# A change to a kernel

A Trainium2 kernel in raw Bass. Each change is traced through the code before it is run; then its result is given, and at the end why.

## The inputs

From the reference program:

~~~python
D_MODEL = 1024
BATCH = 1
SEQ = 512
DEPTH = 2
N_MIXERS = 2
RMS_EPS = 1e-6
NEG_INF = -1e30
A_HEADS = 16
A_KV_HEADS = 4
A_HEAD_DIM = D_MODEL // A_HEADS
A_WINDOW = 128
A_BLOCK = 128
A_IN = (A_HEADS + 2 * A_KV_HEADS) * A_HEAD_DIM
B_HEADS = 8
B_HEAD_DIM = D_MODEL // B_HEADS
B_CONV = 4
B_CHUNK = 64
B_IN = 4 * D_MODEL + 4 * B_HEADS
N_GROUPS = 4
EXPERTS_PER_GROUP = 8
N_EXPERTS = N_GROUPS * EXPERTS_PER_GROUP
TOP_K = 2
D_EXPERT = D_MODEL // 4
kernel_name = "hybrid_swa_gdn_hmoe_encoder"
_drawn_inputs = setup_inputs
def setup_inputs(seed: int = 0) -> dict:
    key = jax.random.key(seed)
    ks = jax.random.split(key, 24)
    n_a = (DEPTH + 1) // 2
    n_b = DEPTH // 2
    f32 = jnp.float32
    def nrm(k, shape, fan_in):
        return jax.random.normal(k, shape, f32) * fan_in ** -0.5
    def gain(k, shape):
        return 1.0 + 0.02 * jax.random.normal(k, shape, f32)
    dt = jnp.exp(jax.random.uniform(ks[12], (n_b, 2, B_HEADS), f32, math.log(1e-3), math.log(1e-1)))
    return {
        "x": jax.random.normal(ks[0], (BATCH, SEQ, D_MODEL), f32),
        "norm_mix": gain(ks[1], (DEPTH, D_MODEL)),
        "norm_ffn": gain(ks[2], (DEPTH, D_MODEL)),
        "attn_w_in": nrm(ks[3], (n_a, D_MODEL, A_IN), D_MODEL),
        "attn_q_gain": gain(ks[4], (n_a, A_HEAD_DIM)),
        "attn_k_gain": gain(ks[5], (n_a, A_HEAD_DIM)),
        "attn_sink": 0.5 * jax.random.normal(ks[6], (n_a, A_HEADS), f32),
        "attn_w_out": nrm(ks[7], (n_a, A_HEADS * A_HEAD_DIM, D_MODEL), A_HEADS * A_HEAD_DIM),
        "gdn_w_in": nrm(ks[8], (n_b, D_MODEL, B_IN), D_MODEL),
        "gdn_conv": nrm(ks[9], (n_b, B_CONV, 3 * D_MODEL), B_CONV),
        "gdn_a_log": jnp.log(jax.random.uniform(ks[10], (n_b, 2, B_HEADS), f32, 1.0, 16.0)),
        "gdn_dt_bias": dt + jnp.log(-jnp.expm1(-dt)),
        "gdn_o_gain": gain(ks[11], (n_b, B_HEAD_DIM)),
        "gdn_w_out": nrm(ks[13], (n_b, D_MODEL, D_MODEL), D_MODEL),
        "moe_w_group": nrm(ks[14], (DEPTH, D_MODEL, N_GROUPS), D_MODEL),
        "moe_b_group": 0.01 * jax.random.normal(ks[15], (DEPTH, N_GROUPS), f32),
        "moe_w_expert": nrm(ks[16], (DEPTH, D_MODEL, N_EXPERTS), D_MODEL),
        "moe_b_expert": 0.01 * jax.random.normal(ks[17], (DEPTH, N_EXPERTS), f32),
        "moe_w_gate": nrm(ks[18], (DEPTH, N_EXPERTS, D_MODEL, D_EXPERT), D_MODEL),
        "moe_w_up": nrm(ks[19], (DEPTH, N_EXPERTS, D_MODEL, D_EXPERT), D_MODEL),
        "moe_w_down": nrm(ks[20], (DEPTH, N_EXPERTS, D_EXPERT, D_MODEL), D_EXPERT),
    }
def setup_inputs(seed=0):
    import zlib
    import numpy as np
    out = dict(_drawn_inputs(seed))
    spreads = {}
    factors = {'attn_k_gain': 2.669, 'gdn_o_gain': 2.962, 'moe_b_group': 2.872, 'attn_sink': 3.303}
    for name, (base, spread) in spreads.items():
        noise = np.random.default_rng([zlib.crc32(name.encode()), seed]).standard_normal(out[name].shape)
        drawn = base * np.exp(spread * noise) if base else spread * noise
        out[name] = __import__('jax').numpy.asarray(drawn.astype(out[name].dtype))
    for name, factor in factors.items():
        out[name] = (out[name] * factor).astype(out[name].dtype)
    return out
~~~

## The kernel

This version passes the check below. Parts that the changes do not touch are left out, as marked.

~~~python
import numpy as np
import concourse.bass as bass
from concourse import mybir
from concourse.alu_op_type import AluOpType as ALU
from contextlib import ExitStack
F32 = mybir.dt.float32
F32R = mybir.dt.float32r
I32 = mybir.dt.int32
ACT = mybir.ActivationFunctionType
AX = mybir.AxisListType.X
P = 128
D = 1024
SEQ = 512
# ... lines 14 to 22 left out
B_HEADS, B_DK = 8, 128
# ... lines 24 to 38 left out
def build(nc, ap, out):
    ctx = ExitStack()
    with ctx:
# ... lines 42 to 91 left out
        Q_AT = 17408 - 4096
# ... lines 93 to 213 left out
            def step(self, ins):
                self.wait(self.mark(ins))
# ... lines 216 to 223 left out
        def norm_dve(dve, k, t):
# ... lines 225 to 227 left out
            dve.tensor_scalar(norm_s[:, 1, t:t + 1], norm_s[:, 0, t:t + 1], 1.0 / D, EPS,
                              ALU.mult, ALU.add).then_inc(ln["mean"], 1)
# ... lines 230 to 323 left out
        def route_dve(dve, l, t):
            dve.wait_ge(s["routed"], TT * l + t + 1)
            dve.tensor_tensor(logits[:, t, :], route_bank(t)[:, 0:GROUPS + EXPERTS], router_b[:, l, :], ALU.add
                              ).then_inc(s["logits"], 1)
        x_half = sem("x_half")
        def project_back_dve(dve, k, tpk):
            for half in range(2):
                for t in range(TT):
# ... lines 332 to 334 left out
                    dve.tensor_tensor(dst, dst, bank[u % 4][:, :], ALU.add).then_inc(x_half, 1)
# ... lines 336 to 373 left out
        wide = cut(Q_AT - 1024, 2, SEQ)
# ... lines 375 to 379 left out
        a.update(wide=a["roots"], inverted=a["sums"], spread=a["proj"], spread_kept=a["proj_free"], o_high=a["weights"], o_low=a["biased"])
# ... lines 381 to 488 left out
        def spread_pe(pe, hp):
            pe.wait_ge(a["wide"], WIDE + hp + 1)
# ... lines 491 to 495 left out
            for n in range(TT):
                last = pe.transpose(bank[7][:, n * P:(n + 1) * P], wide[:, hp % 2, n * P:(n + 1) * P], ident[:, :])
# ... lines 498 to 567 left out
        def attention_dve(dve, o):
            o.step(dve.scalar_tensor_tensor(out=dist, in0=dist, scalar=-1.0, in1=dist, op0=ALU.mult, op1=ALU.max))
            unit = 0
            def invert(hp):
# ... lines 572 to 574 left out
                o.step(dve.tensor_tensor(row_sum[:, 2, g], row_sum[:, 0, g], row_sum[:, 1, g], ALU.add))
# ... lines 576 to 581 left out
            def squares(i, t):
# ... lines 583 to 585 left out
                    o.wait(o.mark(dve.tensor_reduce(head_ss[:, u, 0, 0:heads],
                                      square[:, u % 2, 0:heads * A_DH].rearrange("p (h d) -> p h d", d=A_DH),
                                      AX, ALU.add)))
                    dve.tensor_scalar(head_ss[:, u, 1, 0:heads], head_ss[:, u, 0, 0:heads], 1.0 / A_DH, EPS,
                                      ALU.mult, ALU.add).then_inc(a["sums"], 1)
# ... lines 591 to 608 left out
            for G in range(UNITS_A // 4 + 3):
                for n in range(4):
                    u = 4 * G + n
                    if u < UNITS_A:
# ... lines 613 to 619 left out
                        dve.tensor_tensor_reduce(out=s_ring[:, u % SCORES, 0:w], in0=bank[u % 3][:, 0:w],
                                                 in1=bias_of(head)[:, at:at + w], scale=1.0, scalar=-3e38,
                                                 op0=ALU.add, op1=ALU.max,
# ... lines 623 to 639 left out
                if 4 * G < UNITS_A:
# ... lines 641 to 646 left out
                    if G % 2:
                        eight = slice(8 * hp, 8 * hp + 8)
                        dve.wait_ge(a["negmax"], G + 1)
                        dve.tensor_tensor(by_block(row_sum[:, 1, eight]), by_block(top[:, 1, eight]),
                                          sink[:, 2 * hp:2 * hp + 2].unsqueeze(1).to_broadcast([P, TT, 2]),
                                          ALU.add).then_inc(a["sink_less"], 1)
# ... lines 653 to 673 left out
        def attention_pool(pool):
# ... lines 675 to 679 left out
            def widen(hp):
# ... lines 681 to 684 left out
                pool.tensor_copy(wide[:, hp % 2, :].rearrange("p (u d) -> p u d", d=A_DH),
                                 row_sum[:, 2, g].unsqueeze(2).to_broadcast([P, 8, A_DH])).then_inc(a["wide"], 1)
            for u in range(8):
                root(u)
            for h in range(A_HEADS):
                if h >= 3:
                    pool.wait_ge(a["biased"], 8 * (h // 2 - 1) if h >= 4 else 1)
                pool.tensor_scalar(bias_of(h), dist, -slopes[h], 0.0, ALU.mult,
                                   ALU.add).then_inc(a["bias"], 1)
# ... lines 694 to 701 left out
        DIRS, LEVELS = 2, 7
# ... lines 703 to 734 left out
        def masks_dve(dve, o):
# ... lines 736 to 761 left out
            dve.tensor_scalar(move[:, 1:TOP], stay[:, 1:TOP], -1.0, 1.0, ALU.mult, ALU.add)
            o.step(dve.tensor_tensor(swap, swap, incl_s[:, 0, :], ALU.add))
# ... lines 764 to 1069 left out
        def moe_dve(dve, l, o):
# ... lines 1071 to 1084 left out
            o.step(dve.tensor_scalar(oh_g, oh_g, -1.0, -REPEL, ALU.add, ALU.mult))
            e4 = "p t (g e) -> p t g e"
            o.step(dve.tensor_tensor(masked[:, 0].rearrange(e4, g=GROUPS),
                                     logits[:, :, GROUPS:].rearrange(e4, g=GROUPS),
                                     oh_g.unsqueeze(3).to_broadcast([P, TT, GROUPS, PER_GROUP]), ALU.add))
            first_max(masked[:, 0], EXPERTS, 1, oh[:, 0])
            o.step(dve.scalar_tensor_tensor(out=masked[:, 1], in0=oh[:, 0], scalar=2 * REPEL, in1=masked[:, 0],
                                            op0=ALU.mult, op1=ALU.add))
            first_max(masked[:, 1], EXPERTS, 2, oh[:, 1])
            dve.tensor_tensor(oh_sum, oh[:, 0], oh[:, 1], ALU.add).then_inc(s["onehots"], 1)
# ... lines 1095 to 1105 left out
            o.step(dve.tensor_reduce(rank_f.rearrange("p k t -> p (k t)"), masked.rearrange("p k t e -> p (k t) e"),
                                     AX, ALU.add))
# ... lines 1108 to 1118 left out
            dve.tensor_tensor(picks[0], picks[0], picks[1], ALU.add).then_inc(pick["made"], 1)
# ... lines 1120 to 1122 left out
            for w in range(2):
                last = dve.tensor_scalar(idx_i[:, w, :], bank[2][:, w * EXPERTS:(w + 1) * EXPERTS],
                                         first_of[:, w:w + 1], None, ALU.add)
# ... lines 1126 to 1132 left out
            o.step(dve.tensor_reduce(pos_f.rearrange("p k t -> p (k t)"), masked.rearrange("p k t e -> p (k t) e"),
                                     AX, ALU.add))
            o.step(dve.tensor_tensor(pos_f, pos_f, rank_f, ALU.add))
# ... lines 1136 to 1138 left out
            o.step(dve.tensor_reduce(stat[:, 7, :], g_exp, AX, ALU.add))
            o.step(dve.tensor_scalar(stat[:, 8, :], stat[:, 6, :], 1.0, None, ALU.add))
# ... lines 1141 to 1157 left out
            def late(e, j, after):
                after(dma=2)
                dve.tensor_copy(idx_st[0:SLOTS, 0, :], late_f[0:SLOTS, :]).then_inc(late_step[l], 1)
                dve.tensor_scalar(idx_st[SLOTS:P, 0, :], late_f[SLOTS:P, :], 1.0, None, ALU.add
# ... lines 1162 to 1169 left out
        def combine_best(dve, t, o):
# ... lines 1171 to 1173 left out
            o.step(dve.scalar_tensor_tensor(out=x[:, t, :], in0=y_in[t][:, 0, :],
                                            scalar=stat[:, 10, t:t + 1], in1=x[:, t, :],
                                            op0=ALU.mult, op1=ALU.add))
        def combine_second(dve, t):
            dve.scalar_tensor_tensor(out=x[:, t, :], in0=y_in[t][:, 1, :],
                                     scalar=stat[:, 11, t:t + 1], in1=x[:, t, :],
                                     op0=ALU.mult, op1=ALU.add).then_inc(s["combined"], 1)
        def finish_dve(dve, o):
            dve.wait_ge(x_again, 16 * TT * 2)
            for k in range(2):
                for t in range(TT):
                    dve.wait_ge(y_sent[TT * k + t], Y_SENT[TT * k + t] + 16)
                    for c in (slice(0, D),) if (k, t) != (1, TT - 1) else (slice(0, HALF), slice(HALF, D)):
                        last = dve.scalar_tensor_tensor(out=x[:, t, c], in0=y_in[t][:, k, c],
                                                        scalar=stat[:, 10 + k, t:t + 1], in1=x[:, t, c],
                                                        op0=ALU.mult, op1=ALU.add)
# ... lines 1190 to 1265 left out
        small = {n: gl.take(TT, DIRS * B_HEADS) for n in
                 ("a", "e", "bias", "g", "gc", "tot", "eg", "lb", "dl", "kd")}
# ... lines 1268 to 1274 left out
        NB = DIRS * B_HEADS
        g = {n: sem("gdn_" + n) for n in (
            "split", "small", "act", "dve",
# ... lines 1278 to 1303 left out
        def col(name, c, hf, d):
            at = d * B_HEADS + hf * HH
            return small[name][:, c, at:at + HH].unsqueeze(2).to_broadcast([P, HH, P])
        def one(name, c, hf, d, h):
            at = d * B_HEADS + hf * HH + h
            return small[name][:, c, at:at + 1]
# ... lines 1310 to 1312 left out
            return b[:, 0:HH * HB].rearrange("p (h n) -> p h n", h=HH)
        def loads_gdn(sp):
            sp.dma_start(ab_w[:, :, :], rows(ap["gdn_w_in"][0])[:, :, 4 * D:]).then_inc(const_in, 16)
            sp.dma_start(g_rows[:, 0:NB], ap["gdn_a_log"].rearrange("a d h -> a (d h)").to_broadcast([P, NB])
                         ).then_inc(const_in, 16)
            sp.dma_start(g_rows[:, NB:2 * NB], ap["gdn_dt_bias"].rearrange("a d h -> a (d h)").to_broadcast([P, NB])
                         ).then_inc(const_in, 16)
            for h in range(B_HEADS):
                sp.dma_start(o_gain[h * P // B_HEADS:(h + 1) * P // B_HEADS, :],
                          ap["gdn_o_gain"].rearrange("a (q c) -> (a q) c", c=KC)).then_inc(const_in, 16)
            sp.dma_start(conv_rows[:, :], ap["gdn_conv"][0].rearrange("k (m p) -> (k m) p", p=P)
                         ).then_inc(const_in, 16)
        def units():
            for hf in range(HALVES):
                for w in range(3):
                    for h in range(HH):
                        yield 12 * hf + 4 * w + h, hf, w, h, (8 * hf + 4 * w + h if w < 2 else None)
        UNITS = list(units())
        QUARTERS = [(), (0, 1), (2, 3), ()]
        def unit_sum(pe, U, cols):
            n, h = GB + U // 4, U % 4
            for c in range(KC):
                if h == 0 and cols.start == 0:
                    split_done(pe, n, c)
                last = three(pe, bank[U % 4][:, cols], panel_parts(n, c, slice(h * P, (h + 1) * P)),
                             ht_parts(3, c, cols), c == 0, c == KC - 1)
            return last
        def first_unit_half(pe, U):
            unit_sum(pe, U, slice(0, SEQ // 2))
        def gdn_pe(pe):
            pe.wait_ge(const_in, GDN_CONSTS_IN)
            for t in range(TT):
                turned(pe, 3, t)
            pe.transpose(bank[5][:, 0:CONV * CHANNELS], conv_rows[:, :], ident[0:CONV * CHANNELS, 0:CONV * CHANNELS]
                         ).then_inc(g["small"], 1)
            for hf in range(HALVES):
                for U, _, w, h, V in UNITS[12 * hf:12 * hf + 12]:
                    if U >= 4:
                        pe.wait_ge(g["conv"], U - 3)
                    if h == 0 and w == 0 and hf:
                        pe.wait_ge(g["s"], 6)
                        pe.wait_ge(g["qc"], 6)
                        pe.wait_ge(g["o2"], 8)
                    unit_sum(pe, U, slice(0 if U >= 4 else SEQ // 2, SEQ)).then_inc(g["proj"], 1)
                    if U % 12 >= 1:
                        to_tokens_pe(pe, UNITS[U - 1])
                    if U % 12 >= 2:
                        to_channels_pe(pe, UNITS[U - 2])
                    if U == 0:
                        gates_pe(pe)
                    if U == 1:
                        gate_rows_pe(pe)
                    if U == 9:
                        decays_pe(pe)
                pe.wait_ge(g["kt"], 8 * (hf + 1))
                pe.wait_ge(g["dve"], 4)
                rows_pe(pe, 4 * hf, (6, 7))
                pe.wait_ge(g["conv"], 12 * hf + 11)
                prods_pe(pe, 4 * hf, (0, 2))
                pe.wait_ge(g["tok"], 12 * hf + 11)
                rows_pe(pe, 4 * hf + 1, (1, 4))
                to_tokens_pe(pe, UNITS[12 * hf + 11])
                pe.wait_ge(g["tok"], 12 * hf + 12)
                prods_pe(pe, 4 * hf + 1, (3, 5))
                pe.wait_ge(g["exps"], 8 * hf + 2)
                rows_pe(pe, 4 * hf + 2, (6, 7))
                inverse_pe(pe, 2 * hf)
                inverse_pe(pe, 2 * hf + 1)
                for n in range(TT):
                    scan_pe(pe, hf, n)
            pe.wait_ge(g["s"], 12)
            pe.wait_ge(g["qc"], 12)
            pe.wait_ge(g["o2"], 16)
            for half in range(2):
                for t in range(TT):
                    u, n = TT * half + t, GB + 6 + half
                    if u >= 4:
                        pe.wait_ge(g["zs"], u - 3)
                    for c in range(KC):
                        if t == 0:
                            split_done(pe, n, c)
                        last = three(pe, bank[u % 4][:, :], ht_parts(3, c, slice(t * P, (t + 1) * P)),
                                     panel_parts(n, c, slice(0, PANEL)), c == 0, c == KC - 1)
                    last.then_inc(g["zp"], 1)
                    if half and t:
                        pe.wait_ge(g["ready"], t)
                        turn_pe(pe, 4, t - 1)
        def gates_pe(pe):
            pe.wait_ge(g["split"], 2)
            for c in range(KC):
                last = three(pe, bank[7][0:4 * B_HEADS, :], (ab_parts[:, 0, c, :], ab_parts[:, 1, c, :]),
                             ht_parts(3, c, slice(0, SEQ)), c == 0, c == KC - 1)
            last.then_inc(g["small"], 1)
        def gate_rows_pe(pe):
            pe.wait_ge(g["dve"], 1)
            for t in range(TT):
                last = pe.transpose(bank[7][:, t * 32:(t + 1) * 32], ab_t[:, t * P:(t + 1) * P],
                                    ident[0:4 * B_HEADS, 0:4 * B_HEADS])
            last.then_inc(g["small"], 1)
        def decays_pe(pe):
            pe.wait_ge(g["dve"], 3)
            pe.wait_ge(g["kt"], 7)
            for t in range(TT):
                for d in range(DIRS):
                    at = t * NB + d * B_HEADS
                    pe.matmul(bank[6][:, at:at + B_HEADS], incl_of(1 - d),
                              small["g"][:, t, d * B_HEADS:(d + 1) * B_HEADS], start=True, stop=True)
                at = (TT + t) * NB
                last = pe.matmul(bank[6][:, at:at + NB], ones[:, :], small["g"][:, t, :], start=True, stop=True)
            last.then_inc(g["small"], 1)
        def to_tokens_pe(pe, unit):
            U = unit[0]
            pe.wait_ge(g["silu"], U + 1)
            if U >= 2:
                pe.wait_ge(g["tok"], U - 1)
            for t in range(TT):
                last = pe.transpose(bank[4 + U % 2][:, t * P:(t + 1) * P], silu_out[:, U % 2, t * P:(t + 1) * P],
                                    ident[:, :])
            last.then_inc(g["ta"], 1)
        def to_channels_pe(pe, unit):
            U, hf, w, h, V = unit
            if V is None:
                return
            pe.wait_ge(g["tok"], U + 1)
            if V >= 2:
                pe.wait_ge(g["kt"], V - 1)
            elif V == 1:
                pe.wait_ge(g["dve"], 2)
            src = k_tok[:, h] if w else q_tok[:, U % 2]
            for t in range(TT):
                last = pe.transpose(bank[6 + U % 2][:, t * P:(t + 1) * P], src[:, t, :], ident[:, :])
            last.then_inc(g["tc"], 1)
        def four(pe, b, lhs, rhs):
            for h in range(HH):
                last = pe.matmul(bank[b][:, h * P:(h + 1) * P], lhs(h), rhs(h), start=True, stop=True)
            return last
        def turn_four(pe, b, src):
            for h in range(HH):
                last = pe.transpose(bank[b][:, h * P:(h + 1) * P], src[:, h, :], ident[:, :])
            return last
        def cols(c):
            return slice(c * P, (c + 1) * P)
        def rows_pe(pe, n, banks):
            pe.wait_ge(g["gi"], n + 1)
            for d in range(DIRS):
                last = pe.matmul(bank[banks[d]][:, :], (below, upper[:, :])[d], flat(e_of(n)[d]),
                                 start=True, stop=True)
            last.then_inc(g["rows"], 1)
        def prods_pe(pe, n, banks):
            c = cols(chunk_of(n))
            four(pe, banks[0], lambda h: k_tr[:, h, c], lambda h: k_tr[:, h, c])
            four(pe, banks[1], lambda h: k_tr[:, h, c], lambda h: q_tr[:, h, c]).then_inc(g["prods"], 1)
        def by_side(pe, b, lhs, rhs, across=False):
            for h in range(HH):
                for i, side in enumerate(SIDES):
                    to = SIDES[1 - i] if across else side
# ... lines 1469 to 1572 left out
                    last_m(pe, p, slot)
        def scan_pe(pe, hf, n):
            if n == 0:
                pe.wait_ge(g["se"], 24 * hf + 24)
            else:
                for d in range(DIRS):
                    c = cols(chunk(n, d))
                    pe.wait_ge(g["s"], 6 * hf + 2 * (n - 1) + d + 1)
                    pe.wait_ge(g["o2"], 8 * hf + 2 * (n - 1) + d + 1)
                    four(pe, 4 * d, lambda h: k_tr[:, h, c], lambda h: state[:, d, h * P:(h + 1) * P]
                         ).then_inc(g["ks"], 1)
                for d in range(DIRS):
                    c = cols(chunk(n, d))
                    if n >= 2:
                        pe.wait_ge(g["qc"], 6 * hf + 2 * (n - 2) + d + 1)
                    four(pe, 4 * d + 1, lambda h: q_tr[:, h, c], lambda h: state[:, d, h * P:(h + 1) * P]
                         ).then_inc(g["qs"], 1)
            for d in range(DIRS):
                pe.wait_ge(g["xs"], 8 * hf + 2 * n + d + 1)
                if n:
                    pe.wait_ge(g["rr"], 6 * hf + 2 * (n - 1) + d + 1)
                four(pe, 4 * d + 2, lambda h: inverse_of(hf, d)[:, h, :],
                     lambda h: rhs_in[d][:, h, :] if n else v_tok2[:, h, chunk(n, d), :]).then_inc(g["ys"], 1)
            if n < TT - 1:
                for d in range(DIRS):
                    pe.wait_ge(g["kd"], 6 * hf + 2 * n + d + 1)
                    pe.wait_ge(g["yc"], 8 * hf + 2 * n + d + 1)
                    four(pe, 4 * d + 3, lambda h: k_decayed(hf, d)[:, h, :], lambda h: solved[d][:, h, :]
                         ).then_inc(g["su"], 1)
            for d in range(DIRS):
                pe.wait_ge(g["yc"], 8 * hf + 2 * n + d + 1)
                four(pe, 4 * d, lambda h: a_kept(hf, chunk(n, d), d)[:, h, :], lambda h: solved[d][:, h, :]
                     ).then_inc(g["av"], 1)
        def gdn_act(act):
            for hf in range(HALVES):
                for unit in UNITS[12 * hf:12 * hf + 12]:
                    U = unit[0]
                    split_high(act, GB + U // 4 + 1, QUARTERS[U % 4])
                    act.wait_ge(g["proj"], U + 1)
                    if U == 0:
                        act.wait_ge(g["taps"], TAPS + 1)
                    if U == 12:
                        act.wait_ge(g["av"], 8)
                    if U >= 2:
                        act.wait_ge(g["silu"], U - 1)
                    act.activation(conv_acc[:, U % 2, :], bank[U % 4][:, :], ACT.Copy, scale=tap(2, unit)
                                   ).then_inc(g["u"], 1)
                    if U % 12 >= 1:
                        square_act(act, UNITS[U - 1])
                    if U % 12 >= 2:
                        channels_act(act, UNITS[U - 2])
                    act.wait_ge(g["conv"], U + 1)
# ... lines 1625 to 1631 stand in the diff
                if hf == 0:
                    decays_act(act)
                sides_act(act, 4 * hf)
                act.wait_ge(g["a"], 4 * hf + 1)
                fill_units(act, 2 * hf)
                sides_act(act, 4 * hf + 1)
                exps_act(act, 4 * hf + 2, (6, 7))
                inverse_act(act, 2 * hf)
                inverse_act(act, 2 * hf + 1)
                for n in range(TT):
                    scan_act(act, hf, n)
            for half in range(2):
                for t in range(TT):
                    u = TT * half + t
                    act.wait_ge(g["zp"], u + 1)
                    act.activation(z_gate[:, t, half * PANEL:(half + 1) * PANEL], bank[u % 4][:, :], ACT.Silu
                                   ).then_inc(g["zs"], 1)
                    if half == 0:
                        if t >= 2:
                            act.wait_ge(g["oss"], OSS + t - 1)
                        act.wait_ge(g["o2"], 16)
                        act.activation(o_square[:, t % 2, :], hn[:, t, :], ACT.Square).then_inc(g["osq"], 1)
                        if t < 2:
                            split_high(act, GB + 7, (2 * t, 2 * t + 1))
                    else:
                        if t:
                            turn_act(act, 4, t - 1)
                        if t < 2:
                            split_gained_high(act, GB + 8, (2 * t, 2 * t + 1))
            turn_act(act, 4, TT - 1)
            split_gained_high(act, GB + 9)
        def gates_act(act):
            act.activation(g_rows[:, 0:NB], g_rows[:, 0:NB], ACT.Exp).then_inc(g["act"], 1)
            act.wait_ge(g["dve"], 2)
            act.activation(flat(small["e"]), flat(small["e"]), ACT.Exp)
            act.activation(flat(small["bias"]), flat(small["bias"]), ACT.Exp).then_inc(g["act"], 1)
            act.wait_ge(g["act"], 2)
            act.activation(flat(small["e"]), flat(small["e"]), ACT.Ln, bias=1.0)
            act.activation(flat(small["bias"]), flat(small["bias"]), ACT.Ln, bias=1.0).then_inc(g["act"], 1)
        def decays_act(act):
            act.wait_ge(g["dve"], 4)
            act.activation(flat(small["eg"]), flat(small["gc"]), ACT.Exp)
            act.activation(flat(small["dl"]), flat(small["tot"]), ACT.Exp)
            act.activation(flat(small["kd"]), flat(small["kd"]), ACT.Exp).then_inc(g["act"], 1)
        def tap(k, unit):
            U, hf, w, h, V = unit
            at = k * CHANNELS + w * B_HEADS + hf * HH + h
            return conv_w[:, at:at + 1]
        def square_act(act, unit):
            U, hf, w, h, V = unit
            if V is None:
                return
            act.wait_ge(g["ta"], U + 1)
            if V >= 1:
                act.wait_ge(g["ss"], V)
            act.activation(sq, bank[4 + U % 2][:, :], ACT.Square).then_inc(g["sq"], 1)
        def channels_act(act, unit):
            U, hf, w, h, V = unit
            if V is None:
                return
            act.wait_ge(g["tc"], V + 1)
            act.activation((k_tr if w else q_tr)[:, h, :], bank[6 + U % 2][:, :], ACT.Copy,
                           scale=1.0 if w else B_DK ** -0.5).then_inc(g["kt"], 1)
        def exps_act(act, n, banks):
            hf, c = n // 4, chunk_of(n)
            act.wait_ge(g["rows"], n + 1)
            for d in range(DIRS):
                for h in range(HH):
                    last = act.activation(e_of(n)[d][:, h, :], bank[banks[d]][:, h * P:(h + 1) * P], ACT.Exp,
                                          bias=one("lb", c, hf, d, h))
                last.then_inc(g["exps"], 1)
        def last_m_act(act, p, slot):
            n = 2 * p + slot
            act.wait_ge(g["t"], at_level(p, TOP, slot))
            act.copy(flat(m_kept(n // 4, chunk_of(n))), bank[3 * slot + 2][:, :]).then_inc(g["se"], 1)
        def sides_act(act, n):
            act.wait_ge(g["lt"], n + 1)
            for side in SIDES:
                last = act.copy(lt_side_of(n)[side, :, :], lt_of(n)[side, :, side])
            last.then_inc(g["lt_side"], 1)
        def fill_units(act, p):
            for slot in range(2):
                act.copy(st_of[p % 2][slot], by_head_side(unit))
                last = act.copy(r_of(p)[slot], by_head_side(unit))
            last.then_inc(g["act"], 1)
        def inverse_act(act, p):
            first = p % 2 == 0
            for l in range(1, LEVELS):
                for slot in range(2):
                    if l >= 2:
                        act.wait_ge(g["t"], at_level(p, l - 1, slot))
                        act.copy(flat(st_of[p % 2][slot]), bank[3 * slot + 2][:, 0:HH * HB]).then_inc(g["se"], 1)
                if l < TOP:
                    for slot in range(2):
                        act.wait_ge(g["r"], at_level(p, l, slot))
                        act.activation(flat(s_low[slot]), flat(r_of(p)[slot]), ACT.Copy,
                                       scale=move[:, l:l + 1]).then_inc(g["rb"], 1)
                    if first and l == 3:
                        fill_units(act, p + 1)
                    if first and l == 1:
                        exps_act(act, 2 * p + 3, (6, 7))
                    if l == 1 and not first:
                        for slot in range(2):
                            last_m_act(act, p - 1, slot)
                else:
                    for slot in range(2):
                        act.wait_ge(g["top"], 2 * p + slot + 1)
                        for side in SIDES:
                            last = act.copy(s_buf[slot][side, :, side], top_sum[slot][side, :, :])
                        last.then_inc(g["top_kept"], 1)
                if first and l >= 4 and l < LEVELS - 1:
                    sides_act(act, 2 * p + l - 2)
            if not first:
                for slot in range(2):
                    last_m_act(act, p, slot)
        def scan_act(act, hf, n):
            if n:
                for d in range(DIRS):
                    c = chunk(n, d)
                    act.wait_ge(g["qs"], 6 * hf + 2 * (n - 1) + d + 1)
                    if n == TT - 1:
                        act.wait_ge(g["qa"], 4 * hf + d + 1)
                    for h in range(HH):
                        head = hf * HH + h
                        dst = hn[:, c, head * P:(head + 1) * P] if n == 1 else q_part[d][:, h, :]
                        last = act.activation(dst, bank[4 * d + 1][:, h * P:(h + 1) * P], ACT.Copy,
                                              scale=one("eg", c, hf, d, h))
                    last.then_inc(g["qc"], 1)
            for d in range(DIRS):
                act.wait_ge(g["ys"], 8 * hf + 2 * n + d + 1)
                act.copy(flat(solved[d]), bank[4 * d + 2][:, :]).then_inc(g["yc"], 1)
        def gdn_pool(pool, o):
            for hf in range(HALVES):
                for U, _, w, h, V in UNITS[12 * hf:12 * hf + 12]:
                    split_low(pool, GB + U // 4 + 1, QUARTERS[U % 4])
                    if V is not None:
                        pool.wait_ge(g["ss"], V + 1)
                        o.step(pool.tensor_scalar(qk_ss[:, 1, V, :], qk_ss[:, 0, V, :], EPS, 0.0, ALU.add, ALU.add))
                        pool.tensor_tensor(qk_ss[:, 1, V, :], qk_ss[:, 1, V, :], mhalf[:, 0:TT], ALU.pow
                                           ).then_inc(g["rs"], 1)
                if hf == 0:
                    pool.wait_ge(g["dve"], 3)
                inverse_pool(pool, o, 2 * hf)
                inverse_pool(pool, o, 2 * hf + 1)
                for n in range(TT):
                    scan_pool(pool, hf, n)
            for t in range(TT):
                pool.wait_ge(g["oss"], OSS + t + 1)
                pool.tensor_tensor(o_ss[:, 2, t, :], o_ss[:, 1, t, :], mhalf[:, 0:B_HEADS], ALU.pow
                                   ).then_inc(g["ors"], 1)
        def triangle(pool, dst, src, d):
            return pool.affine_select(out=dst, in_=src, compare_op=ALU.is_ge, fill=0.0, base=0,
                                      pattern=[[0, HH], [1 if d == 0 else -1, P]],
                                      channel_multiplier=-1 if d == 0 else 1)
        def spread_pool(pool, n):
            hf, c = n // 4, chunk_of(n)
            if n % 4:
                pool.wait_ge(g["proj"], 12 * hf + 12)
            elif hf:
                pool.wait_ge(g["a"], n - 3)
            for d in range(DIRS):
                last = pool.tensor_tensor(e_of(n)[d], by_head(incl_of(1 - d)), col("g", c, hf, d), ALU.mult)
            last.then_inc(g["gi"], 1)
        def select_pool(pool, n):
            for d in range(DIRS):
                pool.wait_ge(g["exps"], 2 * n + d + 1)
                triangle(pool, e_of(n)[d], e_of(n)[d], d).then_inc(g["sel"], 1)
        def top_pool(pool, o, p, slot):
            pool.wait_ge(g["r"], at_level(p, TOP, slot))
            if p:
                pool.wait_ge(g["top_kept"], 2 * (p - 1) + slot + 1)
            o.step(pool.tensor_tensor(top_sum[slot], r_of(p)[slot], by_head_side(unit), ALU.subtract))
            pool.wait_ge(g["sn"], at_level(p, TOP - 1, slot))
            pool.tensor_tensor(top_sum[slot], top_sum[slot], s_low[slot], ALU.add).then_inc(g["top"], 1)
        def mask_pool(pool, p, l, slot):
            n = 2 * p + slot
            if l == 1:
                pool.wait_ge(g["lt_side"], n + 1)
                if p:
                    pool.wait_ge(g["y"], at_level(p - 1, TOP - 1, slot))
            else:
                pool.wait_ge(g["y"], at_level(p, l - 1, slot))
            pool.tensor_tensor(lm[slot], lt_side_of(n), by_head_side(level[l]), ALU.mult).then_inc(g["lm"], 1)
        def inverse_pool(pool, o, p):
            first = p % 2 == 0
            if first:
                for slot in range(2):
                    spread_pool(pool, 2 * p + slot)
                select_pool(pool, 2 * p)
                spread_pool(pool, 2 * p + 2)
                select_pool(pool, 2 * p + 1)
                mask_pool(pool, p, 1, 0)
                spread_pool(pool, 2 * p + 3)
                mask_pool(pool, p, 1, 1)
                select_pool(pool, 2 * p + 2)
            for l in range(2, TOP):
                for slot in range(2):
                    mask_pool(pool, p, l, slot)
                if first and l == 3:
                    select_pool(pool, 2 * p + 3)
            if first:
                for slot in range(2):
                    mask_pool(pool, p + 1, 1, slot)
            for slot in range(2):
                top_pool(pool, o, p, slot)
        def scan_pool(pool, hf, n):
            if n == 0:
                pool.wait_ge(g["se"], 24 * hf + 24)
            for d in range(DIRS):
                if n:
                    pool.wait_ge(g["ys"], 8 * hf + 2 * (n - 1) + d + 1)
                triangle(pool, inverse_of(hf, d), m_kept(hf, chunk(n, d)), d).then_inc(g["xs"], 1)
            if n < TT - 1:
                for d in range(DIRS):
                    if n:
                        pool.wait_ge(g["su"], 6 * hf + 2 * (n - 1) + d + 1)
                    pool.tensor_tensor(k_decayed(hf, d), k_tok[:, :, chunk(n, d), :], col("kd", chunk(n, d), hf, d),
                                       ALU.mult).then_inc(g["kd"], 1)
            if n >= 2:
                pool.wait_ge(g["o2"], 8 * hf + 4)
                for d in range(DIRS):
                    dst = hn[:, chunk(n, d), hf * PANEL:(hf + 1) * PANEL]
                    pool.wait_ge(g["qc"], 6 * hf + 2 * (n - 1) + d + 1)
                    pool.tensor_tensor(dst, dst, flat(q_part[d]), ALU.add).then_inc(g["qa"], 1)
        sm = {n: flat(v) for n, v in small.items()}
        def gates_dve(dve, o):
            wide = g_rows[:, NB:2 * NB].unsqueeze(1).to_broadcast([P, TT, NB])
            dve.wait_ge(const_in, GDN_CONSTS_IN)
            dve.wait_ge(g["small"], 3)
# ... lines 1861 to 1866 stand in the diff
                                     op1=ALU.min).then_inc(g["dve"], 1)
        def log_decays_dve(dve, o):
            dve.wait_ge(g["dve"], 2)
            dve.tensor_scalar(sm["lb"], sm["lb"], 0.0, None, ALU.min)
            o.step(dve.tensor_scalar(sm["a"], sm["a"], 0.0, None, ALU.max))
            dve.wait_ge(g["act"], 3)
            o.step(dve.tensor_tensor(sm["g"], sm["a"], sm["e"], ALU.add))
            o.step(dve.tensor_tensor(sm["lb"], sm["lb"], sm["bias"], ALU.subtract))
            dve.scalar_tensor_tensor(out=small["g"], in0=small["g"], scalar=-1.0,
                                     in1=g_rows[:, 0:NB].unsqueeze(1).to_broadcast([P, TT, NB]),
                                     op0=ALU.mult, op1=ALU.mult).then_inc(g["dve"], 1)
        def decays_dve(dve, o):
            dve.wait_ge(g["small"], 4)
            dve.tensor_copy(sm["gc"], bank[6][:, 0:TT * NB])
            o.step(dve.tensor_copy(sm["tot"], bank[6][:, TT * NB:2 * TT * NB]))
            o.step(dve.tensor_tensor(sm["kd"], sm["tot"], sm["gc"], ALU.subtract))
            dve.tensor_tensor(sm["kd"], sm["kd"], sm["lb"], ALU.add).then_inc(g["dve"], 1)
        def gdn_dve(dve, o):
            dve.wait_ge(g["small"], 1)
            dve.tensor_copy(conv_w, bank[5][:, 0:CONV * CHANNELS]).then_inc(g["taps"], 1)
            dve.wait_ge(g["taps"], TAPS + 1)
            for hf in range(HALVES):
                for unit in UNITS[12 * hf:12 * hf + 12]:
                    U = unit[0]
                    dve.wait_ge(g["u"], U + 1)
                    for k in (1, 0, 3):
                        to, of = (slice(2 - k, SEQ), slice(0, SEQ - 2 + k)) if k < 2 else (slice(0, SEQ - 1), slice(1, SEQ))
                        acc = conv_acc[:, U % 2, to]
                        last = dve.scalar_tensor_tensor(out=acc, in0=bank[U % 4][:, of], scalar=tap(k, unit), in1=acc,
                                                        op0=ALU.mult, op1=ALU.add)
                        if k < 3:
                            o.step(last)
                    last.then_inc(g["conv"], 1)
                    if U % 12 >= 1:
                        tokens_dve(dve, o, UNITS[U - 1])
                    if U == 0:
                        dve.wait_ge(g["small"], 2)
# ... lines 1904 to 1910 stand in the diff
                tokens_dve(dve, o, UNITS[12 * hf + 11])
                inverse_dve(dve, o, 2 * hf)
                inverse_dve(dve, o, 2 * hf + 1)
                if hf == 0:
                    dve.wait_ge(g["act"], 4)
                    o.step(dve.tensor_scalar(sm["e"], sm["eg"], -1.0, None, ALU.mult))
                for n in range(TT):
                    scan_dve(dve, hf, n)
            for t in range(TT):
                dve.wait_ge(g["osq"], OSQ + t + 1)
                o.step(dve.tensor_reduce(o_ss[:, 0, t, :],
                                         o_square[:, t % 2, :].rearrange("p (h n) -> p h n", h=B_HEADS), AX, ALU.add))
                dve.tensor_scalar(o_ss[:, 1, t, :], o_ss[:, 0, t, :], 1.0 / B_DK, EPS, ALU.mult, ALU.add
                                  ).then_inc(g["oss"], 1)
                if t in (1, 2):
                    split_low(dve, GB + 7, (2 * t - 2, 2 * t - 1))
                if t:
                    unit_rows_dve(dve, o, t - 1)
            unit_rows_dve(dve, o, TT - 1)
            for t in range(TT):
                dve.wait_ge(g["zs"], TT + t + 1)
                dve.tensor_tensor(hn[:, t, :], hn[:, t, :], z_gate[:, t, :], ALU.mult).then_inc(g["ready"], 1)
                if t:
                    turn_dve(dve, 4, t - 1)
                if t in (1, 2):
                    split_gained_low(dve, GB + 8, (2 * t - 2, 2 * t - 1))
            turn_dve(dve, 4, TT - 1)
            split_gained_low(dve, GB + 9)
        def unit_rows_dve(dve, o, t):
            ot = hn[:, t, :].rearrange("p (h n) -> p h n", h=B_HEADS)
            dve.wait_ge(g["ors"], ORS + t + 1)
            o.step(dve.tensor_tensor(ot, ot, o_ss[:, 2, t, :].unsqueeze(2).to_broadcast([P, B_HEADS, B_DK]), ALU.mult))
        def tokens_dve(dve, o, unit):
            U, hf, w, h, V = unit
            src = bank[4 + U % 2][:, :].rearrange("p (t n) -> p t n", t=TT)
            if V is None:
                dve.wait_ge(g["ta"], U + 1)
                dve.tensor_copy(v_tok2[:, h], src).then_inc(g["tok"], 1)
                return
            dve.wait_ge(g["sq"], V + 1)
            dve.tensor_reduce(qk_ss[:, 0, V, :], sq.rearrange("p (t n) -> p t n", t=TT), AX, ALU.add
                              ).then_inc(g["ss"], 1)
            dve.wait_ge(g["rs"], V + 1)
            if w == 0 and V % 8 >= 2:
                dve.wait_ge(g["tc"], V - 1)
            dve.tensor_tensor(k_tok[:, h] if w else q_tok[:, U % 2], src,
                              qk_ss[:, 1, V, :].unsqueeze(2).to_broadcast([P, TT, P]), ALU.mult
                              ).then_inc(g["tok"], 1)
        def sum_e(dve, n):
            dve.wait_ge(g["sel"], 2 * n + 2)
            return dve.tensor_tensor(flat(lt_of(n)), flat(e_of(n)[0]), flat(e_of(n)[1]), ALU.add)
        def make_lt(dve, n, b):
# ... lines 1963 to 2044 left out
        def scan_dve(dve, hf, n):
            if n:
                for d in range(DIRS):
                    c = chunk(n, d)
                    dve.wait_ge(g["ks"], 6 * hf + 2 * (n - 1) + d + 1)
                    for h in range(HH):
                        last = dve.scalar_tensor_tensor(out=rhs_in[d][:, h, :], in0=bank[4 * d][:, h * P:(h + 1) * P],
                                                        scalar=one("e", c, hf, d, h), in1=v_tok2[:, h, c, :],
                                                        op0=ALU.mult, op1=ALU.add)
                    last.then_inc(g["rr"], 1)
            if n < TT - 1:
                for d in range(DIRS):
# ... lines 2057 to 2060 left out
                    else:
                        for h in range(HH):
                            o_ = slice(h * P, (h + 1) * P)
                            last = dve.scalar_tensor_tensor(out=state[:, d, o_], in0=state[:, d, o_],
                                                            scalar=one("dl", c, hf, d, h), in1=bank[4 * d + 3][:, o_],
                                                            op0=ALU.mult, op1=ALU.add)
                    last.then_inc(g["s"], 1)
            for d in range(DIRS):
# ... lines 2069 to 2077 left out
                dve.tensor_tensor(dst, dst, bank[4 * d][:, :], ALU.add).then_inc(g["o2"], 1)
# ... lines 2079 to 2351 left out
~~~

## The check

Each version is built for the chip and then run in the instruction-level simulator with its race detector on. The run must end, and the outputs must be finite and agree with the reference within bounds. A version can fail by a data race, a semaphore race, a deadlock, NaN or inf, wrong values, a read of memory that it has not written, or a refusal by the build. The simulator fills memory that was never written with NaN and refuses most reads of bytes that still belong to an earlier tile.

## Change 1, to the kernel above

~~~diff
--- before.py
+++ after.py
@@ -1625,7 +1625,7 @@
                     if U >= 2:
                         act.wait_ge(g["ta"], U - 1)
                     act.activation(silu_out[:, U % 2, :], conv_acc[:, U % 2, :], ACT.Silu).then_inc(g["silu"], 1)
-                    if U == 2:
+                    if U == 5:
                         gates_act(act)
                 exps_act(act, 4 * hf, (6, 7))
                 exps_act(act, 4 * hf + 1, (1, 4))
@@ -1861,6 +1861,7 @@
             ab = bank[7][:, 0:TT * 32].rearrange("p (t n) -> p t n", t=TT)
             dve.tensor_copy(small["lb"], ab[:, :, NB:])
             o.step(dve.tensor_tensor(small["a"], ab[:, :, 0:NB], wide, ALU.add))
+        def below_zero_dve(dve):
             dve.scalar_tensor_tensor(out=sm["e"], in0=sm["a"], scalar=-1.0, in1=sm["a"], op0=ALU.mult,
                                      op1=ALU.min)
             dve.scalar_tensor_tensor(out=sm["bias"], in0=sm["lb"], scalar=-1.0, in1=sm["lb"], op0=ALU.mult,
@@ -1904,7 +1905,9 @@
                         dve.tensor_copy(ab_t, bank[7][0:4 * B_HEADS, :]).then_inc(g["dve"], 1)
                     if U == 1:
                         gates_dve(dve, o)
-                    if U == 3:
+                    if U == 4:
+                        below_zero_dve(dve)
+                    if U == 7:
                         log_decays_dve(dve, o)
                     if U == 10:
                         decays_dve(dve, o)
~~~

### Trace

1. The hunks in order.
 - Hunk 1, `gdn_act`: `gates_act(act)` moves from unit 2 to unit 5. It touches `g_rows`, `small["e"]`, `small["bias"]`, and semaphores `g["dve"]` (wait 2) and `g["act"]` (increments to 3).
 - Hunk 2, `gates_dve`: the function is cut after the add into `small["a"]`. The two `min` instructions writing `sm["e"]` and `sm["bias"]`, with the `g["dve"]` increment, become `below_zero_dve`.
 - Hunk 3, `gdn_dve`: `gates_dve` stays at unit 1, `below_zero_dve` goes to unit 4, and `log_decays_dve` moves from unit 3 to unit 7.

2. Data of the split function. Does `below_zero_dve` read finished bytes? It reads `sm["a"]` and `sm["lb"]`, flat views of `small` by `sm = {n: flat(v) ...}`. Both are written in `gates_dve`: `dve.tensor_copy(small["lb"], ...)` and then `o.step(dve.tensor_tensor(small["a"], ...))`. `o.step` waits on the mark of the add. The Trainium skill gives VectorE a strict FIFO queue and says a wait or an intervening op removes a stale same-engine read. Here the add and its wait stand between the copy and the reader, and three units of conv work follow. The operands are unchanged SBUF tensors, so legality is unchanged. This closes.

3. Values of `g["dve"]` in the printed code. Unit 0: `dve.tensor_copy(ab_t, ...).then_inc(g["dve"], 1)` gives 1. The `bias` instruction gives 2, `log_decays_dve` gives 3 (it opens with `dve.wait_ge(g["dve"], 2)`), and `decays_dve` gives 4, matching `act.wait_ge(g["dve"], 4)` in `decays_act`. Value 2 therefore used to arrive in DVE unit 1 and now arrives in DVE unit 4.

4. ScalarE and the log decays. `gates_act` at unit 5 waits for `g["dve"]` 2 from DVE unit 4, and DVE unit 7 waits `g["act"]` 3. DVE units 5 and 6 need `g["u"]` 6 and 7. `g["u"]` 6 is issued before `gates_act` in ACT unit 5, and 7 comes after it. Taken between these two engines alone, no cycle forms: DVE unit 4 precedes ACT's wait, and ACT's `Ln` precedes DVE unit 7. `decays_pe` at unit 9 waits `g["dve"]` 3, made in DVE unit 7, which needs `g["proj"]` 8, from PE unit 7. That wait also closes.

5. The remaining early waiter on value 2 is in `to_channels_pe`: `elif V == 1: pe.wait_ge(g["dve"], 2)`. It guards bank 7 (`bank[6 + U % 2]` with U = 1), which holds the gate rows that `gates_dve` reads. When does PE meet it? `units()` yields for U = 1: hf 0, w 0, h 1, V = 1. `gdn_pe` calls `to_channels_pe(pe, UNITS[U - 2])` under `if U % 12 >= 2`, so UNITS[1] is handled in PE's iteration U = 3.

6. PE by hand.
 - U = 0: `g["proj"]` 1, then `gates_pe`.
 - U = 1: `g["proj"]` 2, tokens of unit 0, `gate_rows_pe` after `g["dve"]` 1.
 - U = 2: `g["proj"]` 3, tokens of unit 1, channels of unit 0 (V = 0, no `g["dve"]` wait).
 - U = 3: `g["proj"]` 4, tokens of unit 2, then channels of unit 1: `g["tok"]` 2, then `g["dve"]` 2.
 
 PE's iteration U = 4, whose `unit_sum(...).then_inc(g["proj"], 1)` would give 5, stands behind that wait in PE's stream.

7. Can DVE reach `below_zero_dve` without it? DVE's iteration U = 4 opens with `dve.wait_ge(g["u"], 5)`. The fifth `g["u"]` increment is ACT's `conv_acc` activation of unit 4, after `act.wait_ge(g["proj"], 5)`. That needs PE's U = 4 projection. `first_unit_half` makes no increment, so nothing earlier can supply the fifth count.

8. The ring is PE U = 3 waits `g["dve"]` 2; DVE U = 4 waits `g["u"]` 5; ACT U = 4 waits `g["proj"]` 5; that increment is queued in PE behind its own wait. No timing changes this, because each link is a program-order link or a count. In the old order, DVE unit 1 needed only `g["u"]` 2 and `g["small"]` 3, both made before PE's U = 3 wait.

9. Is a race met earlier? Up to the stall, `small["e"]` and `small["bias"]` are untouched, and bank 7's next writer is still behind the wait. No wrong access precedes the stall.

10. Forecast: the data side of the split holds, but the moved `g["dve"]` increment lies behind PE's own wait for it. PE, ScalarE and VectorE stop around units 3 and 4 on every schedule, so the run should end in a deadlock.

Verdict before the run: it deadlocks (chance of passing: 2 in 100).

### Result

The version deadlocked.

~~~text
DeadlockException: Deadlock detected!
simulate(): machine quiescent with 30 timeline(s) still parked — deadlock:
  core 0 I-1159: parked on SemWait { wait: SyncWait { sync_type: semaphore, id: 212, ant_name: Some("gdn_ss"), wait_mode: sem_ge_imm, wait_value: Some(4), wait_reg: None }, receive_overhead_ns: 35 }
  core 0 I-12199: parked on SemWait { wait: SyncWait { sync_type: semaphore, id: 207, ant_name: Some("gdn_u"), wait_mode: sem_ge_imm, wait_value: Some(5), wait_reg: None }, receive_overhead_ns: 7 }
[cut]
~~~

## Trying a fix

Step 8's ring is the fault: I-12199, parked on `gdn_u` 5, is VectorE's unit 4, and I-1159, on `gdn_ss` 4, is Pool's V = 3 behind it. `below_zero_dve` must run at unit 3, the last whose waits PE satisfies before its `g["dve"]` 2 wait.

~~~diff
--- before.py
+++ after.py
@@ -1906,5 +1906,5 @@
                     if U == 1:
                         gates_dve(dve, o)
-                    if U == 4:
+                    if U == 3:
                         below_zero_dve(dve)
                     if U == 7:
~~~

VectorE unit 3 needs `g["u"]` 4 and, for the tokens of unit 2, `g["sq"]` 3 and `g["tc"]` 1. PE supplies `g["proj"]` 4, `g["ta"]` 3 and `g["tc"]` 1 before its guarded wait, and ScalarE issues both of its counts before `channels_act` for unit 1. The values of `g["dve"]` keep their order, and bank 7 stays guarded. The left-out lines and the later `gates_act` are a small remaining risk. Chance of passing: 93 in 100.

The patched version passed the check.

The run confirms that unit 3 breaks the ring and that no fault remains that the simulator detects; the patched version was not run on a chip. The patch cures the cycle. It gives up one unit of the postponement, and PE's bank 7 wait still covers two `min` instructions that never read the bank. Another place is the end of `gates_dve`: an increment after its last bank 7 read, with later counts raised. The list of unit 3's waits above leaves out `g["rs"]` 3, for the tokens of unit 2. Pool makes it after VectorE's `g["ss"]` 3, so it needs nothing behind PE's guarded wait.

## Why change 1 failed

The rule comes from the code: a wait cannot precede, in its engine's stream, work that its own increment depends on. Before the change, the count for which `to_channels_pe` waits was made in DVE unit 1, from projections that PE had already issued. A chip would hang too: the Trainium skill names an unsatisfiable set of semaphore waits as a cause of hangs (not run).

The trace in hindsight. The forecast was right, by the true cause. Steps 5 to 8 decided it.

Step 8 is false where it says "DVE unit 1 needed only `g["u"]` 2 and `g["small"]` 3". `tokens_dve` of unit 0 runs first there and waits `g["sq"]` 1 and `g["rs"]` 1, and `gates_dve` waits `const_in`. None of these needs PE past U = 3, so the conclusion stands. The links of the ring hold as dependencies, but ScalarE does not reach its unit 4: it parks in unit 3, where `channels_act` of unit 1 waits for `g["tc"]` 2, which is also behind PE's `g["dve"]` 2 wait.

Step 2's claim that the split data are ordered was not tested by the failing run, which stops before `below_zero_dve`. The patched version runs it at unit 3, two units of conv work after `gates_dve`, and passed with the race detector on.

To carry over. When an instruction that carries a semaphore increment is moved later in its engine's stream, list every wait that needs that increment and check that the new place does not need, directly or through other engines, work queued behind one of those waits.
